# A change to a kernel

A Trainium2 kernel in raw Bass. Each change is traced through the code before it is run; then its result is given, and at the end why.

## The inputs

From the reference program:

~~~python
D_MODEL = 1024
BATCH = 1
SEQ = 2048
DEPTH = 1
DEC_BATCH = 8
DEC_SEQ = 4
PAST_LEN = 16384
PAGE_SIZE = 128
POOL_WIDTH = D_MODEL
POOL_WINDOWS = (2, 4, 8, 16)
N_POOL_GROUPS = len(POOL_WINDOWS)
POOL_GROUP_DIM = POOL_WIDTH // N_POOL_GROUPS
POOL_BUF = max(POOL_WINDOWS) - 1
RET_HEADS = 4
RET_QK_DIM = D_MODEL // RET_HEADS
RET_V_DIM = 2 * D_MODEL // RET_HEADS
RET_QK_WIDTH = RET_HEADS * RET_QK_DIM
RET_V_WIDTH = RET_HEADS * RET_V_DIM
RET_CHUNK = 128
ROPE_BASE = 10000.0
EPS = 1e-6
IN_WIDTHS = (POOL_WIDTH, POOL_WIDTH, RET_QK_WIDTH, RET_QK_WIDTH, RET_V_WIDTH, RET_V_WIDTH, 2 * D_MODEL)
IN_WIDTH = sum(IN_WIDTHS)
IN_SPLITS = tuple(int(s) for s in np.cumsum(IN_WIDTHS)[:-1])
kernel_name = "pool_retention_gated_hybrid_step"
_drawn_inputs = setup_inputs
def setup_inputs(seed: int = 0) -> dict:
    key = jax.random.key(seed)
    ks = jax.random.split(key, 16)
    f32 = jnp.float32
    nrm = jax.random.normal
    return {
        "x_prompt": nrm(ks[0], (BATCH, SEQ, D_MODEL), f32),
        "x_sample": nrm(ks[1], (DEC_BATCH, DEC_SEQ, D_MODEL), f32),
        "state_pool": nrm(ks[2], (DEPTH, DEC_BATCH, POOL_BUF, POOL_WIDTH), f32),
        "state_ret": 0.1 * nrm(ks[3], (DEPTH, DEC_BATCH, RET_HEADS, RET_QK_DIM, RET_V_DIM), f32),
        "g_norm": 1.0 + 0.02 * nrm(ks[4], (DEPTH, D_MODEL), f32),
        "w_in": nrm(ks[5], (DEPTH, D_MODEL, IN_WIDTH), f32) * D_MODEL ** -0.5,
        "b_gate": 0.02 * nrm(ks[6], (DEPTH, 2 * D_MODEL), f32),
        "w_pool_group": nrm(ks[7], (DEPTH, N_POOL_GROUPS, POOL_GROUP_DIM, POOL_GROUP_DIM), f32) * POOL_GROUP_DIM ** -0.5,
        "pool_scale": 1.0 + 0.02 * nrm(ks[8], (DEPTH, POOL_WIDTH), f32),
        "gn_ret": 1.0 + 0.02 * nrm(ks[9], (DEPTH, RET_V_WIDTH), f32),
        "w_branch_pool": nrm(ks[10], (DEPTH, POOL_WIDTH, D_MODEL), f32) * POOL_WIDTH ** -0.5,
        "w_branch_ret": nrm(ks[11], (DEPTH, RET_V_WIDTH, D_MODEL), f32) * RET_V_WIDTH ** -0.5,
        "w_out": nrm(ks[12], (DEPTH, D_MODEL, D_MODEL), f32) * D_MODEL ** -0.5,
        "g_final": 1.0 + 0.02 * nrm(ks[13], (D_MODEL,), f32),
    }
def setup_inputs(seed=0):
    import zlib
    import numpy as np
    out = dict(_drawn_inputs(seed))
    spreads = {}
    factors = {'b_gate': 8.0, 'pool_scale': 8.0, 'gn_ret': 8.0, 'g_final': 2.744}
    for name, (base, spread) in spreads.items():
        noise = np.random.default_rng([zlib.crc32(name.encode()), seed]).standard_normal(out[name].shape)
        drawn = base * np.exp(spread * noise) if base else spread * noise
        out[name] = __import__('jax').numpy.asarray(drawn.astype(out[name].dtype))
    for name, factor in factors.items():
        out[name] = (out[name] * factor).astype(out[name].dtype)
    return out
~~~

## The kernel

This version passes the check below. Parts that the changes do not touch are left out, as marked.

~~~python
from contextlib import ExitStack
import numpy as np
import concourse.bass as bass
from concourse import mybir
F32 = mybir.dt.float32
F32R = mybir.dt.float32r
ALU = mybir.AluOpType
ACT = mybir.ActivationFunctionType
P = 128
D = 1024
SEQ = 2048
T = 512
NB = SEQ // T
NT = T // P
KT = D // P
HEADS = 4
DK = 256
DV = 512
CHUNK = 256
NC = T // CHUNK
GROUPS = 4
WINDOWS = (2, 4, 8, 16)
GW = D // GROUPS
HIST = max(WINDOWS) - 1
SB = 8
ST = 4
S = SB * ST
# ... lines 28 to 31 left out
NS = 2
KH = KT // 2
PROD = 7
A11B11, A12B21, S2T2, S1T1, S3T3, S4B22, A22T4 = range(PROD)
# ... lines 36 to 49 left out
NJ = len(FIRST)
ALL = NS * NJ
# ... lines 52 to 54 left out
def kind(j):
    return JOBS[j][0]
# ... lines 57 to 60 left out
    return sum(kind(i) in kinds for i in range(j))
# ... lines 62 to 73 left out
LAST_UNITS |= {first + KT - 1: (name, 4 * p + 4) for name, pair in (("bp", (BP0, BP1)), ("out", (OUT0, OUT1)))
               for p, first in enumerate(pair)}
SROWS = 96
SCOLS = 3 * P
# ... lines 78 to 83 stand in the diff
    inv = (np.float32(10000.0) ** (-np.arange(0, DK, 2, dtype=np.float32) / np.float32(DK))).astype(np.float32)
    def angles(pos):
# ... lines 86 to 91 left out
    rope = np.zeros((HEADS, 2, NS, P, 2, 2 * T), np.float32)
    for h in range(HEADS):
        for i, scale in enumerate((g[h] ** (local + 1.0), g[h] ** -(local + 1.0) * DK ** -0.5)):
# ... lines 95 to 115 left out
    return {
        "c_rope": rope, "c_mask": mask, "c_count": count.reshape(P, -1),
        "c_ident": np.eye(P, dtype=np.float32),
        "c_sample_cos": two(dcos), "c_sample_sin": two(dsin),
        "c_sample": sample, "c_sample_decay": sample_decay, "c_sample_mask": sample_mask, "c_sample_row": row,
# ... lines 121 to 130 stand in the diff
        k = self.names[part].index(name) + 1 if name else 0
        return h * self.length["head"] + (base + k) if part == "head" else base + k
def build(nc, io):
    with ExitStack() as ctx:
        place = [16512]
        def at(name, shape, dt=F32):
# ... lines 137 to 150 left out
        base = place[0]
# ... lines 152 to 175 left out
        sm_out = at("sm_out", [SROWS, SCOLS])
# ... lines 177 to 226 left out
        stats = at("stats", [P, NT, 6])
        mean_var = at("mean_var", [P, NT, 2])
        var_eps = at("var_eps", [P, NT])
# ... lines 230 to 241 left out
        og = at("og", [P, NT, DV])
# ... lines 243 to 272 left out
        s_p = [at(f"s_p{i}", [P, 4, 2, SCOLS]) for i in range(2)]
        s_pt = at("s_pt", [S, 6, 2, SCOLS])
# ... lines 275 to 286 left out
        s_c = at("s_c", [P, HEADS, 3])
# ... lines 288 to 299 left out
        s_v = at("s_v", [P, DV], F32R)
        s_v_whole = at("s_v_whole", [S, DV])
        s_norm = at("s_norm", [S, DV])
        s_og = at("s_og", [S, DV])
# ... lines 304 to 308 left out
        s_u = at("s_u", [S, D])
        s_z = at("s_z", [S, D])
        hist_rows = at("hist_rows", [16, D])
        banks = [ctx.enter_context(nc.psum_tensor(f"bank{i}", [P, 512], F32)) for i in range(8)]
# ... lines 313 to 323 left out
        def sem(name):
            return ctx.enter_context(nc.semaphore(name))
        ident_in, consts_in, norm_b_in, fills = (
# ... lines 327 to 333 left out
        w_summed, wa_hi_done, wa_lo_done, product = (
# ... lines 335 to 337 left out
        sx_ready, sm_mm, sm_copied, sm_stored = sem("sx_ready"), sem("sm_mm"), sem("sm_copied"), sem("sm_stored")
# ... lines 339 to 341 left out
        z_sig, z_mul, g_sig = sem("z_sig"), sem("z_mul"), sem("g_sig")
# ... lines 343 to 353 left out
        o_mm, bn_done, var_ready, o_pow, bias_ready, normed = (
            sem("o_mm"), sem("bn_done"), sem("var_ready"), sem("o_pow"), sem("bias_ready"), sem("normed"))
# ... lines 356 to 366 left out
        hist_mm, hist_copied = sem("hist_mm"), sem("hist_copied")
        s_consts_in, s_late_in, s_rest_out = sem("s_consts_in"), sem("s_late_in"), sem("s_rest_out")
        s_state_in = [sem(f"s_state_in{i}") for i in range(SB)]
        s_state_out = [sem(f"s_state_out{i}") for i in range(4)]
        s_w_in = [sem(f"s_w_in{i}") for i in range(SRING)]
        s_p_in = [sem(f"s_p_in{i}") for i in range(2)]
        s_pt_in = sem("s_pt_in")
# ... lines 374 to 397 stand in the diff
        block = ctx.enter_context(nc.Block())
        def x_place(n):
# ... lines 400 to 404 left out
        def x_operand(n, i):
            buf, sums, _last = x_place(n)
# ... lines 407 to 453 left out
        def turn_scale(j):
# ... lines 455 to 460 stand in the diff
            if n >= TURNED:
# ... lines 462 to 484 left out
        def _(sp):
# ... lines 486 to 515 left out
            def weights(j):
                if j >= 2:
                    sp.wait_ge(wa_lo_done, PROD * (j - 2) + S4B22 + 1)
# ... lines 519 to 522 left out
            def rope_tables(j):
# ... lines 524 to 528 left out
                sp.dma_start(tabs[:], io["c_rope"][h, "qk".index(what), sb]).then_inc(tabs_in, 16)
            def sample_tokens():
                sp.wait_ge(x_turned, PROD * NS * PAIRS)
                sp.dma_start(sm_x[:], io["x_sample"].rearrange("q t d -> (q t) d")).then_inc(xs_in[0], 16)
# ... lines 533 to 539 stand in the diff
                if what in ("k", "v"):
                    for q in range(4):
# ... lines 542 to 546 left out
                for t in range(2):
# ... lines 548 to 554 left out
                    elif what == "z":
                        sp.wait_ge(z_mul, 2 * before(j, "z", "zp") + t + 1)
                        sp.dma_start(z_d[b, i, part], out).then_inc(c_stored[j % 2], 16)
# ... lines 558 to 563 left out
                    elif what == "gate":
                        sp.wait_ge(g_sig, 3 * before(j, "gate") + 3)
# ... lines 566 to 605 left out
            done = PROD * (ALL - 1)
# ... lines 607 to 753 left out
            for out, src in ((s_c[:], io["c_sample"][0:HEADS].rearrange("h p n -> p h n")),
# ... lines 755 to 759 left out
                sp.dma_start(out, src, allow_slow_non_contiguous=True).then_inc(s_consts_in, 16)
            def job(h, i):
# ... lines 762 to 776 stand in the diff
                    sp.dma_start(s_pt[:, i], src).then_inc(s_pt_in, 16)
            def load_states(h):
                for q in seqs:
                    if h:
                        sp.wait_ge(s_act.sem, s_act.done("head", h - 1, f"scaled{q}"))
                    src = io["state_ret"][0, q, h].rearrange("(k p) v -> p k v", p=P)
                    sp.dma_start(s_in[:, q], src).then_inc(s_state_in[q], 16)
            def load_pair(n):
                if n >= SRING:
                    sp.wait_ge(s_w_used, n - SRING + 1)
# ... lines 787 to 794 left out
                sp.dma_start(s_w[:, n % SRING, :, 0:src.shape[-1]], src.rearrange("(k p) c -> p k c", p=P))\
                    .then_inc(s_w_in[n % SRING], 16)
            load_parts(0)
            load_states(0)
            for out, src in ((s_final_g[:], io["g_final"].rearrange("(o d) -> o d", o=1).broadcast_to([S, D])),
                             (s_gate_b[:].rearrange("p g c -> p (g c)"), io["b_gate"].broadcast_to([S, 2 * D])),
                             (s_pool_s[:], io["pool_scale"].broadcast_to([S, D])),
                             (s_x[:], io["x_sample"].rearrange("q t d -> (q t) d"))):
                sp.dma_start(out, src, allow_slow_non_contiguous=True).then_inc(s_late_in, 16)
# ... lines 804 to 816 stand in the diff
        @block.gpsimd
        def _(pool):
            pool.memset(half[:], -0.5).then_inc(fills, 1)
            pool.memset(history[:], 0.0).then_inc(fills, 1)
            pool.wait_ge(fills, 1)
# ... lines 822 to 825 left out
            def x_sums(n):
                buf, sums, _last = x_place(n)
# ... lines 828 to 833 left out
            def weight_sums(j, steps):
# ... lines 835 to 841 left out
                if 1 in steps:
                    pool.wait_ge(w_summed, 4 * j + 1)
                    if j:
                        pool.wait_ge(wa_lo_done, PROD * (j - 1) + A22T4 + 1)
# ... lines 846 to 883 left out
            for b in range(NB):
                for h in range(HEADS):
                    hb = b * HEADS + h
                    for c in range(NC):
                        pool.wait_ge(var_ready, 2 * hb + c + 1)
                        w = slice(2 * c, 2 * c + 2)
                        pool.tensor_tensor(inv_std[:, w], var_eps[:, w], half[:, 0:2], ALU.pow).then_inc(o_pow, 1)
# ... lines 891 to 893 left out
            pool.sem_inc(s_pow.sem, 1)
            def inverse_std(part, h, name):
                pool.wait_ge(s_dve.sem, s_dve.done(part, h, name))
                pool.tensor_tensor(s_small[:, 1:2], s_small[:, 0:1], half[0:S, 0:1], ALU.pow).then_inc(s_pow.sem, 1)
            pool.wait_ge(s_consts_in, 16 * 7)
            pool.memset(s_ext[:, :, :, 0:1], 0.0).then_inc(fills, 1)
            pool.memset(s_y[:], 0.0).then_inc(fills, 1)
            pool.memset(s_qm[:], 0.0).then_inc(fills, 1)
            for h in range(HEADS):
                part = s_pt
# ... lines 904 to 911 stand in the diff
                for q in seqs:
                    if q == 5:
                        inverse_std("head", h, "var_eps")
                    pool.wait_ge(s_act.sem, s_act.done("head", h, f"scaled{q}"))
                    pool.dma_start(io["ret_sample"][0, q, h].rearrange("(k p) v -> p k v", p=P), s_out[:, q % 4])\
                        .then_inc(s_state_out[q % 4], 16)
            for k in range(4):
                pool.wait_ge(s_state_out[k], HEADS * (16 * SB // 4))
            pool.wait_ge(s_act.sem, s_act.done("head", HEADS - 1, "u"))
# ... lines 921 to 924 left out
            pool.wait_ge(s_dve.sem, s_dve.done("tail", 0, "final"))
            pool.dma_start(io["y_sample"].rearrange("q t d -> (q t) d"), s_x[:]).then_inc(s_rest_out, 16)
            pool.wait_ge(s_rest_out, 16 * (SB + 2))
# ... lines 928 to 930 left out
        def _(pe):
# ... lines 932 to 942 left out
            def one_product(j, i):
                n = PROD * j + i
                bank = banks[3 * (j % 2) + (0, 1, 0, 2, 0, 2, 0)[i]]
                first = i in (A11B11, A12B21, S1T1)
# ... lines 947 to 964 left out
                for k in range(KH):
                    mm = split_product(bank[:], wa_hi[:, s, k, :], wa_lo[:, s, k, :], xa_hi[:, i, k, :],
                                       xa_lo[:, i, k, :], first and k == 0, k == KH - 1, not first)
                if j >= NJ and i in (A11B11, A12B21, S1T1, S4B22):
                    mm = sample(j, i, s)
                mm.then_inc(product, 1)
            def sample(j, i, s):
# ... lines 972 to 982 stand in the diff
                    mm = pe.matmul(out, x, wa_lo[:, s, k, :], start=False, stop=k == KH - 1, skip_group_check=True)
# ... lines 984 to 1038 left out
            def scores(hb):
# ... lines 1040 to 1054 left out
            def update(hb, c):
# ... lines 1056 to 1067 left out
            def output(hb, c):
                s, b, h = hb % 2, hb // HEADS, hb % HEADS
                cross = c or b
                first = out_bank(hb, c)
# ... lines 1072 to 1116 left out
            def group(b, g):
# ... lines 1118 to 1120 left out
                if g == 0:
                    pe.wait_ge(normed, 4 * (b + 1) * HEADS)
# ... lines 1123 to 1140 left out
            def project(b, p, kts):
                outs = ((0, 1, 6, 7), (2, 3, 4, 5))[p]
                pe.wait_ge(m_gated, KT * b + 4 * p + 4)
                for kt in kts:
# ... lines 1145 to 1147 left out
                    for i, out in enumerate(outs):
                        w = slice(i * P, (i + 1) * P)
                        mm = split_product(banks[out][:, :], m_hi[:, kt, w], m_lo[:, kt, w], w_hi[:, u % RING, :],
                                           w_lo[:, u % RING, :], kt == 0, kt == KT - 1)
                        if kt == KT - 1:
                            mm.then_inc(out_mm, 1)
# ... lines 1154 to 1160 stand in the diff
            for b in range(NB):
                for h in range(HEADS):
                    hb = b * HEADS + h
                    update(hb, 0)
# ... lines 1165 to 1190 left out
            pe.sem_inc(s_mm.sem, s_mm.credit)
            def wait(part, h, name, steps=s_dve):
                pe.wait_ge(steps.sem, steps.done(part, h, name))
# ... lines 1194 to 1199 left out
            def unit(n, k, bank, lhs, first, last, at_col=0, width=512):
                if k % 2 == 0:
                    pe.wait_ge(s_w_in[n % SRING], 16 * (n // SRING + 1))
# ... lines 1203 to 1207 left out
                for k in range(KT):
                    unit(n0 + k // 2, k, bank, lhs[:, k, :], k == 0, k == KT - 1)
# ... lines 1210 to 1217 stand in the diff
                    mm = pe.matmul(banks[0][0:S, 0:S], s_qkt[:, 2 + a, :], s_qkt[:, a, :], start=a == 0, stop=a == 1)
                mm.then_inc(s_mm.sem, 1)
# ... lines 1220 to 1222 left out
                if kt % 4 == 3:
                    mm.then_inc(hist_mm, 1)
# ... lines 1225 to 1235 stand in the diff
                    for a in range(2):
                        mm = pe.matmul(banks[((4, 5), (7, 0))[q % 2][a]][:, :], s_km[:, q, a * P:(a + 1) * P], s_v[:],
                                       start=True, stop=True)
                    mm.then_inc(s_mm.sem, 1)
                for q in seqs:
                    pe.wait_ge(s_state_in[q], h * 16 + 16)
                    for a in range(2):
                        mm = pe.matmul(banks[1][0:S, :], s_qm[:, a, q * S:(q + 1) * S], s_in[:, q, a, :],
                                       start=False, stop=q == SB - 1 and a == 1)
                    if q == SB - 1:
                        mm.then_inc(s_mm.sem, 1)
                    if q:
                        update(q - 1)
# ... lines 1249 to 1258 stand in the diff
            for g in range(GROUPS):
                for k in range(2):
                    unit(SMIX + g, k, (1, 7)[g // 2], s_pool[:, 2 * g + k].rearrange("p q t -> p (q t)"),
                         k == 0, k == 1, (g % 2) * GW, GW)
            wait("tail", 0, "gated1")
            transposes(0, s_mix[:], KT).then_inc(s_mm.sem, 1)
            wait("tail", 0, "pg_t", s_act)
            panel(SBP, 4, s_pgt)
            panel(SBP + 4, 5, s_pgt)
            wait("tail", 0, "m_added1")
            transposes(6, s_g[:, 0:2].rearrange("p g c -> p (g c)"), KT).then_inc(s_mm.sem, 1)
            wait("tail", 0, "m_t", s_act)
# ... lines 1271 to 1273 left out
        def _(act):
            def squares(n):
                _buf, sums, last = x_place(n)
# ... lines 1277 to 1285 left out
            def x_high(n, i):
                act.wait_ge(x_turned, PROD * n + i + 1)
                act.activation(xa_hi[:, i, :, n * P:(n + 1) * P], banks[1 + i][:].rearrange("p (k t) -> p k t", k=KH),
                               ACT.Copy).then_inc(x_hi_done, 1)
# ... lines 1290 to 1346 left out
            def gate(j, t, e):
# ... lines 1348 to 1351 left out
            def z_sigmoid(j, t):
# ... lines 1353 to 1358 left out
                act.activation(tmp[t][:], c_out[:, j % 2, t], ACT.Sigmoid).then_inc(z_sig, 1)
            def turn_high(j, q):
                n = 4 * before(j, "k", "v") + q
                turned_free(act, n)
                act.wait_ge(turn_mm, n + 1)
                act.activation(turned[:, n % TURNED, 0].rearrange("p i d -> p (i d)"), banks[turn_bank(j, q)][:], ACT.Copy,
                               scale=turn_scale(j)).then_inc(turn_hi, 1)
            def rope_high(j, t):
                act.wait_ge(rope_done, 2 * before(j, "q", "k") + t + 1)
                act.activation(qk_high[t][:], c_out[:, j % 2, t], ACT.Copy).then_inc(qk_hi_done, 1)
            def sample_tokens(i):
# ... lines 1370 to 1372 left out
                if i == 3:
                    act.wait_ge(x_pow, NS * PAIRS + 1)
                    act.activation(sm_n[:], sm_x[:], ACT.Copy, scale=x_inv[0:S, 0:1]).then_inc(x_normed, 1)
                if i == 6:
# ... lines 1377 to 1379 left out
                    for k in (0, 2):
                        act.activation(sx[:, :, k * S:(k + 1) * S], sm_t[:], ACT.Copy).then_inc(x_copied, 1)
# ... lines 1382 to 1388 left out
                    if n == PAIRS - 1 and i < SLOTS:
                        weight_high(i)
# ... lines 1391 to 1402 stand in the diff
                    if kind(j) == "gate":
                        if i == S2T2:
                            gate(j, 0, 0)
                        if i == S4B22:
# ... lines 1407 to 1418 left out
                    if j == NJ - 1:
# ... lines 1420 to 1433 stand in the diff
                act.wait_ge(raw_in[u % RAW], 16 * (u // RAW + 1))
                if u >= RING:
# ... lines 1436 to 1438 left out
                act.activation(w_hi[:, u % RING, 0:width], raw[:, u % RAW, 0:width], ACT.Copy).then_inc(w_hi_done, 1)
# ... lines 1440 to 1442 left out
            def state_high(hb, c):
# ... lines 1444 to 1452 left out
                act.activation(st_hi[:], state[:, hb % HEADS], ACT.Copy).then_inc(st_hi_done, 1)
            def scores_high(hb, c):
                act.wait_ge(sc_masked, 2 * hb + c + 1)
                act.activation(sc_hi[:, c, :], sc[:, c, :], ACT.Copy).then_inc(sc_hi_done, 1)
            def normalize(hb, c):
# ... lines 1458 to 1460 left out
                for t in range(2):
                    i = 2 * c + t
                    act.activation(og[:, i, :], banks[out_bank(hb, c) + t][:], ACT.Identity, scale=inv_std[:, i:i + 1],
                                   bias=norm_bias[:, i:i + 1]).then_inc(normed, 1)
# ... lines 1465 to 1545 left out
            act.sem_inc(s_act.sem, s_act.credit)
            def do(out, in_, func=ACT.Copy, **k):
                act.activation(out, in_, func, **k).then_inc(s_act.sem, 1)
            def wait(part, h, name, steps=s_dve):
                act.wait_ge(steps.sem, steps.done(part, h, name))
            def used(n):
                act.wait_ge(s_w_used, n)
            def scaled(h, q):
                wait("head", h, f"new{q}_1")
                n = SB * h + q
# ... lines 1556 to 1563 stand in the diff
                do(s_qkt[:].rearrange("p s t -> p (s t)"), banks[7][:, 0:4 * S])
# ... lines 1565 to 1584 stand in the diff
            wait("tail", 0, "pg_t", s_mm)
            do(s_pgt[:].rearrange("p k t -> p (k t)"), banks[0][:, 0:KT * S])
            wait("tail", 0, "m_t", s_mm)
            do(s_mt[:].rearrange("p k t -> p (k t)"), banks[6][:, 0:KT * S])
            wait("tail", 0, "x1")
            do(s_sq[:], s_x[:], ACT.Square, accum_out=s_small[:, 2:3])
        @block.vector
        def _(dve):
            def tt(out, a, b_, op, s):
                return dve.tensor_tensor(out, a, b_, op).then_inc(s, 1)
            def x_variance(n):
# ... lines 1596 to 1599 left out
                dve.tensor_scalar(x_var[:, w], x_sum[:, w], 1.0 / D, EPS, ALU.mult, ALU.add).then_inc(x_var_ready, 1)
# ... lines 1601 to 1608 left out
            def x_sums(n):
                buf, sums, _last = x_place(n)
# ... lines 1611 to 1653 left out
            def rope(j, t, steps):
# ... lines 1655 to 1674 left out
            def windows(j, t):
# ... lines 1676 to 1704 left out
                first = sb == 0 and t == 0
# ... lines 1706 to 1713 left out
            def turn_low(j, q):
                n = 4 * before(j, "k", "v") + q
                turned_free(dve, n)
                dve.wait_ge(turn_hi, n + 1)
                dve.scalar_tensor_tensor(out=turned[:, n % TURNED, 1].rearrange("p i d -> p (i d)"),
                                         in0=banks[turn_bank(j, q)][:], scalar=turn_scale(j),
                                         in1=turned[:, n % TURNED, 0].rearrange("p i d -> p (i d)").bitcast(F32),
                                         op0=ALU.mult, op1=ALU.subtract).then_inc(turn_lo, 1)
# ... lines 1722 to 1753 left out
            for j in range(ALL):
                for i in range(PROD):
                    evict(j, i)
                    weight_low(PROD * j + i + SLOTS)
                    if j and kind(j - 1) in ("q", "k") and i < 2:
# ... lines 1759 to 1766 stand in the diff
                    if kind(j) in ("q", "k") and i >= S4B22:
                        rope(j, 0, (i - S4B22,))
                    if i == S4B22 and kind(j) == "u":
# ... lines 1770 to 1880 left out
            def merge(b, p):
                for c in range(5):
                    d = 4 * p + c
                    if c < 4:
                        dve.wait_ge(bp_mm, KT * b + d + 1)
                        dve.wait_ge(sg_arrived[d // 2], 16 * (2 * b + 2))
                        part = sg[:, d // 2, d % 2, :]
# ... lines 1888 to 1906 left out
            def final(b):
# ... lines 1908 to 1994 left out
            dve.sem_inc(s_dve.sem, s_dve.credit)
            def st(out, a, b_, op):
                dve.tensor_tensor(out, a, b_, op).then_inc(s_dve.sem, 1)
            def stt(out, in0, scalar, in1, op0, op1):
                dve.scalar_tensor_tensor(out=out, in0=in0, scalar=scalar, in1=in1, op0=op0, op1=op1)\
                    .then_inc(s_dve.sem, 1)
            def wait(part, h, name, steps=s_dve):
                dve.wait_ge(steps.sem, steps.done(part, h, name))
            dve.wait_ge(s_consts_in, 16 * 7)
            dve.wait_ge(fills, 3)
            wait("once", 0, "hist", s_mm)
            for k in range(2):
                for_hist = banks[5 + k][:, 0:4 * SB * HIST].rearrange("p (k q r) -> p k q r", k=4, q=SB)
                dve.tensor_copy(s_ext[:, 4 * k:4 * k + 4, :, 1:16], for_hist).then_inc(s_dve.sem, 1)
            for k in range(2):
                dve.wait_ge(hist_mm, k + 1)
                dve.tensor_copy(hist_rows[:, k * 512:(k + 1) * 512], banks[2 + k][0:16, :]).then_inc(hist_copied, 1)
# ... lines 2012 to 2037 stand in the diff
                    st(s_k[w, :], k[w, :], s_k[w, :].bitcast(F32), ALU.subtract)
                wait("head", h, "k_low1")
                for q in seqs:
                    dve.tensor_scalar(s_km[:, q, :], s_k[:].bitcast(F32),
                                      s_row[:, q:q + 1], None, ALU.mult).then_inc(s_dve.sem, 1)
                wait("head", h, "qk_t", s_act)
                own = s_qm[:].rearrange("p a (q r) -> p a q r", r=S + ST)[:, :, :, 0:ST]
                dve.tensor_copy(own, s_qkt[:, 0:2, :].rearrange("p a (q t) -> p a q t", t=ST)).then_inc(s_dve.sem, 1)
                wait("head", h, "scores", s_mm)
# ... lines 2047 to 2054 stand in the diff
                        st(s_in[:, q, a, :], banks[((4, 5), (7, 0))[q % 2][a]][:], s_in[:, q, a, :], ALU.add)
                for q in range(6):
                    add_update(q)
                wait("head", h, "o", s_mm)
                dve.bn_stats(s_small[:, 8:14], banks[1][0:S, :]).then_inc(s_dve.sem, 1)
                wait("head", h, "stats")
                dve.bn_aggr(s_small[:, 6:8], s_small[:, 8:14]).then_inc(s_dve.sem, 1)
                wait("head", h, "mean_var")
# ... lines 2063 to 2068 stand in the diff
                stt(s_small[:, 4:5], s_small[:, 6:7], -1.0, s_small[:, 3:4], ALU.mult, ALU.mult)
                for q in (6, 7):
                    add_update(q)
                wait("head", h, "z_sig", s_act)
                rest = s_pt
                og = s_og[:].rearrange("p (j c) -> p j c", j=2)
                st(og, rest[:, 0:2, 0, P:], og, ALU.mult)
# ... lines 2076 to 2084 stand in the diff
                if h == 0:
                    dve.wait_ge(s_late_in, 16 * 4)
                g = s_g[:, h, :].rearrange("p (j c) -> p j c", j=2)
                st(g, rest[:, 4:6, 0, P:], s_gate_b[:, h, :].rearrange("p (j c) -> p j c", j=2), ALU.add)
                for p in range(2):
                    w = slice(p * 512, (p + 1) * 512)
                    used(4 * h + 2 * p + 2)
                    if p == 0 and h:
                        wait("head", h - 1, "y1")
                    st(s_y[:, w], banks[2 + p][0:S, :], s_y[:, w], ALU.add)
            wait("tail", 0, "u_t", s_mm)
            dve.tensor_copy(s_ext[:, :, :, 16:20], banks[6][:, 0:KT * S].rearrange("p (k q t) -> p k q t", k=KT, t=ST))\
                .then_inc(s_dve.sem, 1)
            src, dst, valid = s_ext, s_wa, 0
            for g in range(GROUPS):
                wait("tail", 0, f"window{g - 1}" if g else "u_t")
# ... lines 2101 to 2104 left out
            for g in range(GROUPS):
                k = slice(2 * g, 2 * g + 2)
                wait("tail", 0, f"window{GROUPS - 1}")
                stt(s_pool[:, k], (s_wa, s_wb)[g % 2][:, k, :, 16:20], 1.0 / WINDOWS[g], s_ext[:, k, :, 16:20],
                    ALU.mult, ALU.subtract)
            for p in range(2):
                w = slice(p * 512, (p + 1) * 512)
                wait("tail", 0, f"gate{2 + p}", s_act)
                wait("tail", 0, None)
# ... lines 2114 to 2157 left out
~~~

## The check

Each version is built for the chip and then run in the instruction-level simulator with its race detector on. The run must end, and the outputs must be finite and agree with the reference within bounds. A version can fail by a data race, a semaphore race, a deadlock, NaN or inf, wrong values, a read of memory that it has not written, or a refusal by the build. The simulator fills memory that was never written with NaN and refuses most reads of bytes that still belong to an earlier tile.

## Change 1, to the kernel above

~~~diff
--- before.py
+++ after.py
@@ -78,6 +78,11 @@
 SRING = 6
 SQ, SV0, SK, SV1, SZP, SU, SZ0, SZ1 = range(8)
 SMIX, SBP, SOUT, SPAIRS = 16, 20, 28, 36
+MM_FRONT = ["qk_t", "scores"]
+ACT_FRONT = ["k_high", "qk_t", "v_whole", "v_high"]
+DVE_SUMS = ["p_sum0", "p_sum1"]
+DVE_ROPE = [f"rope{k}" for k in range(6)]
+DVE_FRONT = ["k_low0", "k_low1"] + [f"km{q}" for q in range(SB)] + ["qm", "masked", "v_low"]
 def gammas():
     return 1.0 - 2.0 ** (-5.0 - np.arange(HEADS, dtype=np.float64))
 def shape_constants():
@@ -121,10 +126,12 @@
     }
 class Steps:
     credit = 1
-    def __init__(self, sem, once, head, tail):
-        self.sem, self.names = sem, {"once": once, "head": head, "tail": tail}
+    def __init__(self, sem, once, head, tail, front=()):
+        self.sem, self.names, self.front = sem, {"once": once, "head": head, "tail": tail}, front
         self.length = {k: len(v) for k, v in self.names.items()}
     def done(self, part, h, name):
+        if part == "head" and name in self.front:
+            part, h = ("head", h - 1) if h else ("once", 0)
         base = 1 + (0 if part == "once" else self.length["once"])
         if part == "tail":
             base += HEADS * self.length["head"]
@@ -374,24 +381,22 @@
         s_w_used, s_pt_sum = sem("s_w_used"), sem("s_pt_sum")
         seqs = range(SB)
         s_pow = Steps(sem("s_pow"), [], ["o"], ["out"])
-        s_mm = Steps(sem("s_mm"), ["hist"],
-                     ["qk_t", "scores"] + [f"update{q}" for q in range(6)] + ["o", "update6", "update7", "og_t"],
-                     ["u_t", "pg_t", "m_t"])
-        s_act = Steps(sem("s_act"), [],
-                      ["k_high", "qk_t", "v_whole", "v_high"] + [f"scaled{q}" for q in range(5)]
-                      + ["normed"] + [f"scaled{q}" for q in range(5, SB)] + ["z_sig", "u", "zp_sig"],
-                      ["gate0", "gate1", "gate2", "gate3", "pg_t", "m_t", "squared"])
-        s_dve = Steps(sem("s_dve"), ["hist0", "hist1"],
-                      ["p_sum0", "p_sum1"] + [f"rope{k}" for k in range(6)] + ["k_low0", "k_low1"]
-                      + [f"km{q}" for q in seqs]
-                      + ["qm", "masked", "v_low"] + [f"new{q}_{a}" for q in range(6) for a in range(2)]
-                      + ["stats", "mean_var", "var", "var_eps", "scale", "bias"]
+        s_mm = Steps(sem("s_mm"), ["hist"] + MM_FRONT,
+                     [f"update{q}" for q in range(6)] + ["o", "update6", "update7", "og_t"] + MM_FRONT,
+                     ["u_t", "pg_t", "m_t"], MM_FRONT)
+        s_act = Steps(sem("s_act"), ACT_FRONT,
+                      [f"scaled{q}" for q in range(5)] + ["z_sig", "u", "zp_sig", "normed"]
+                      + [f"scaled{q}" for q in range(5, SB)] + ACT_FRONT,
+                      ["gate0", "gate1", "gate2", "gate3", "pg_t", "m_t", "squared"], ACT_FRONT)
+        s_dve = Steps(sem("s_dve"), ["hist0", "hist1"] + DVE_SUMS + DVE_ROPE + DVE_FRONT,
+                      [f"new{q}_{a}" for q in range(6) for a in range(2)]
+                      + ["stats", "mean_var", "var", "var_eps"] + DVE_SUMS + ["scale", "bias"]
                       + [f"new{q}_{a}" for q in (6, 7) for a in range(2)]
-                      + ["z_silu", "og", "og_t", "zp_silu", "gate", "y0", "y1"],
+                      + ["z_silu", "og"] + DVE_ROPE + ["og_t"] + DVE_FRONT + ["zp_silu", "gate", "y0", "y1"],
                       ["u_t"] + [f"window{k}" for k in range(GROUPS)] + [f"pooled{g}" for g in range(GROUPS)]
                       + ["gate_y0", "gate_y1",
                          "mixed0", "mixed1", "gated0", "gated1", "m_gated0", "m_added0", "m_gated1", "m_added1",
-                         "x0", "x1", "var", "final"])
+                         "x0", "x1", "var", "final"], DVE_SUMS + DVE_ROPE + DVE_FRONT)
         w_in = io["w_in"][0]
         gamma = gammas()
         last_h = NB * HEADS
@@ -455,6 +460,8 @@
             return float(gamma[JOBS[j][1]] ** CHUNK) if kind(j) == "k" else 1.0
         def turn_bank(j, q):
             return 6 + q % 2 if j < NJ else 7
+        def turn_slot(j):
+            return 2 if j <= NJ else 1
         def turned_free(engine, n):
             if n >= 4 * before(NJ, "k", "v"):
                 new_operands(engine, NJ)
@@ -533,7 +540,7 @@
                 sp.dma_start(sm_g[:], io["g_norm"][0].rearrange("(k p) -> p k", p=P),
                              allow_slow_non_contiguous=True).then_inc(xs_in[0], 16)
             def store_sample(j):
-                sp.wait_ge(sm_copied, 2 * (j - NJ) + 2)
+                sp.wait_ge(sm_copied, j - NJ + 1)
                 sp.dma_start(sp_d[j - NJ], sm_out[:]).then_inc(sm_stored, 16)
             def store(j):
                 what, i, part = JOBS[j]
@@ -762,15 +769,15 @@
                 return sp_d[2 * HEADS - 1 + 8 * h + i][0:2 * S].rearrange("(r t) c -> t r c", r=2)
             def load_parts(h):
                 if h >= 2:
-                    sp.wait_ge(s_dve.sem, s_dve.done("head", h - 1, None))
-                    sp.wait_ge(s_act.sem, s_act.done("head", h - 1, None))
+                    sp.wait_ge(s_dve.sem, s_dve.done("head", h - 2, "v_low"))
+                    sp.wait_ge(s_act.sem, s_act.done("head", h - 2, "v_high"))
                 for i, part in enumerate((SQ, SK, SV0, SV1)):
                     for c in range(COPIES):
                         sp.dma_start(s_p[h % 2][c * S:(c + 1) * S, i], job(h, part)).then_inc(s_p_in[h % 2], 16)
             def load_rest(h):
                 if h:
                     sp.wait_ge(s_dve.sem, s_dve.done("head", h - 1, "gate"))
-                    sp.wait_ge(s_act.sem, s_act.done("head", h, None))
+                    sp.wait_ge(s_act.sem, s_act.done("head", h - 1, "zp_sig"))
                 gates = [sp_d[g if g < 2 * HEADS - 1 else NJ - 1][0:2 * S].rearrange("(r t) c -> t r c", r=2)
                          for g in (2 * h, 2 * h + 1)]
                 for i, src in enumerate((job(h, SZ0), job(h, SZ1), job(h, SZP), job(h, SU), *gates)):
@@ -804,13 +811,15 @@
             sp.dma_start(io["pool_sample"][0][:, 0:HIST - ST, :], io["state_pool"][0][:, ST:HIST, :])\
                 .then_inc(state_stored, 16)
             load_rest(0)
-            for n in range(4):
+            for n in range(SRING):
                 load_pair(n)
+            load_parts(1)
             for h in range(1, HEADS):
-                load_parts(h)
                 load_states(h)
+                if h + 1 < HEADS:
+                    load_parts(h + 1)
                 load_rest(h)
-                for n in range(4 * h, 4 * h + 4):
+                for n in range(4 * h + SRING - 4, min(4 * h + SRING, SMIX)):
                     load_pair(n)
             for n in range(SMIX, SPAIRS):
                 load_pair(n)
@@ -904,8 +913,9 @@
                 pool.wait_ge(s_pt_in, 16 * 6 * (h + 1))
                 pool.tensor_tensor(part[:, :, 0], part[:, :, 0], part[:, :, 1], ALU.add).then_inc(s_pt_sum, 1)
                 pool.wait_ge(s_pt_sum, 2 * h + 1)
-                pool.tensor_tensor(part[:, :, 0, 2 * P:], part[:, :, 0, 2 * P:], part[:, :, 0, 0:P], ALU.add)\
-                    .then_inc(s_pt_sum, 1)
+                both = part[:, :, 0, P:].rearrange("p n (j c) -> p n j c", j=2)
+                first = part[:, :, 0, 0:P].rearrange("p n (j c) -> p n j c", j=1).broadcast_to([S, 6, 2, P])
+                pool.tensor_tensor(both, both, first, ALU.add).then_inc(s_pt_sum, 1)
                 if h == 0:
                     pool.wait_ge(hist_copied, 2)
                     pool.dma_start(io["pool_prompt"][0, 0], hist_rows[1:16, :]).then_inc(s_rest_out, 16)
@@ -972,11 +982,9 @@
                 n = j - NJ
                 if i == A11B11:
                     pe.wait_ge(sx_ready, 1)
-                    if n:
-                        pe.wait_ge(sm_copied, 2 * n)
-                if i == A12B21:
-                    pe.wait_ge(sm_copied, 2 * n + 1)
-                out = banks[6][0:SROWS, 0:P] if i in (A11B11, A12B21) else banks[6][0:SROWS, P:2 * P]
+                    pe.wait_ge(sm_copied, n)
+                c = {A11B11: 0, A12B21: 1}.get(i, 2)
+                out = banks[6][0:SROWS, c * P:(c + 1) * P]
                 for k in range(KH):
                     x = sx[:, k + (0 if i in (A11B11, S1T1) else KH), :]
                     pe.matmul(out, x, wa_hi[:, s, k, :], start=i == A11B11 and k == 0, stop=False, skip_group_check=True)
@@ -1154,7 +1162,7 @@
                     if kt < KT - 1:
                         mm.then_inc(unit_used, 1)
             pe.wait_ge(turn_lo, 4 * before(ALL, "k", "v"))
-            pe.wait_ge(sm_copied, 2 * NJ)
+            pe.wait_ge(sm_copied, NJ)
             scores(0)
             for done in (c11_done, c12_done, c21_done, c22_done):
                 pe.wait_ge(done, ALL)
@@ -1210,8 +1218,9 @@
             pe.wait_ge(out_squared, KT * NB)
             pe.wait_ge(s_consts_in, 16 * 7)
             def front(h):
-                pe.wait_ge(fills, 5)
                 wait("head", h, "rope5")
+                if h:
+                    wait("head", h - 1, "new7_1")
                 transposes(7, s_qk[0:S].rearrange("p s a f -> p (s a f)"), 4).then_inc(s_mm.sem, 1)
                 wait("head", h, "qk_t", s_act)
                 for a in range(2):
@@ -1225,11 +1234,14 @@
             for k in range(2):
                 mm = transposes(5 + k, s_old[:, k * 512:(k + 1) * 512], 4)
             mm.then_inc(s_mm.sem, 1)
-            wait("once", 0, "hist1")
+            pe.wait_ge(hist_copied, 2)
+            front(0)
+            pe.wait_ge(fills, 5)
             for h in range(HEADS):
-                front(h)
-                wait("head", h, "masked")
+                wait("head", h, "v_low")
                 wait("head", h, "v_whole", s_act)
+                if h:
+                    wait("head", h - 1, "normed", s_act)
                 pe.matmul(banks[1][0:S, :], s_sc[:], s_v_whole[:], start=True, stop=False)
                 def update(q):
                     wait("head", h, f"new{q - 2}_1" if q >= 2 else "v_low")
@@ -1249,10 +1261,15 @@
                 update(SB - 1)
                 wait("head", h, "og")
                 transposes(6, s_og[:], 4).then_inc(s_mm.sem, 1)
+                if h + 1 < HEADS:
+                    front(h + 1)
                 wait("head", h, "og_t")
                 for p in range(2):
+                    if h:
+                        wait("head", h - 1, f"y{p}")
                     for v in range(4):
                         unit(4 * h + 2 * p + v // 2, v, 2 + p, s_ogt[:, v, :], v == 0, v == 3)
+            pe.sem_inc(s_mm.sem, len(MM_FRONT))
             wait("head", HEADS - 1, "u", s_act)
             transposes(6, s_u[:], KT).then_inc(s_mm.sem, 1)
             wait("tail", 0, f"pooled{GROUPS - 1}")
@@ -1391,12 +1408,18 @@
             act.wait_ge(consts_in, 16 * 4)
             for j in range(ALL):
                 for i in range(PROD):
+                    if j >= NJ and i == A22T4:
+                        act.wait_ge(product, PROD * j + S4B22 + 1)
+                        if j > NJ:
+                            act.wait_ge(sm_stored, 16 * (j - NJ))
+                        act.activation(sm_out[:], banks[6][0:SROWS, 0:SCOLS], ACT.Copy).then_inc(sm_copied, 1)
                     evict(j, i)
                     weight_high(PROD * j + i + SLOTS)
                     if i == 0 and j and kind(j - 1) in ("z", "zp"):
                         z_sigmoid(j - 1, 1)
-                    if j and kind(j - 1) in ("k", "v") and 2 <= i < 6:
-                        turn_high(j - 1, i - 2)
+                    q = i - turn_slot(j)
+                    if j and kind(j - 1) in ("k", "v") and 0 <= q < 4:
+                        turn_high(j - 1, q)
                     for t in range(2):
                         if i == 2 * t and j and kind(j - 1) in ("q", "k"):
                             rope_high(j - 1, t)
@@ -1420,14 +1443,6 @@
                         x_new_high(i)
                     if j == NJ - 2:
                         sample_tokens(i)
-                    if j >= NJ and i == A11B11:
-                        act.wait_ge(product, PROD * j + A11B11 + 1)
-                        if j > NJ:
-                            act.wait_ge(sm_stored, 16 * (j - NJ))
-                        act.activation(sm_out[:, 0:P], banks[6][0:SROWS, 0:P], ACT.Copy).then_inc(sm_copied, 1)
-                    if j >= NJ and i == A22T4:
-                        act.wait_ge(product, PROD * j + S4B22 + 1)
-                        act.activation(sm_out[:, P:], banks[6][0:SROWS, 0:2 * P], ACT.Copy).then_inc(sm_copied, 1)
             def high(u):
                 if u >= NB * UB:
                     return
@@ -1556,8 +1571,7 @@
                 if n >= 4:
                     act.wait_ge(s_state_out[q % 4], 16 * (n // 4))
                 do(s_out[:, q % 4], s_in[:, q], scale=s_decay[:, h:h + 1])
-            act.wait_ge(s_consts_in, 16 * 7)
-            for h in range(HEADS):
+            def front(h):
                 wait("head", h, "rope5")
                 do(s_k[:], s_qk[:, 1].rearrange("p a f -> p (a f)"))
                 wait("head", h, "qk_t", s_mm)
@@ -1565,20 +1579,26 @@
                 v = s_p[h % 2][:, 2:4, 0, P:]
                 do(s_v_whole[:].rearrange("p (j c) -> p j c", j=2), v[0:S], scale=s_c[0:S, h, 0:1])
                 do(s_v[:].rearrange("p (j c) -> p j c", j=2), v, scale=s_c[:, h, 0:1])
+            act.wait_ge(s_consts_in, 16 * 7)
+            front(0)
+            for h in range(HEADS):
                 for q in range(5):
                     scaled(h, q)
+                act.wait_ge(s_pt_sum, 2 * h + 2)
+                part = s_pt
+                if h:
+                    wait("head", h - 1, "og_t", s_mm)
+                do(s_og[:].rearrange("p (j c) -> p j c", j=2), part[:, 0:2, 0, P:], ACT.Sigmoid)
+                w = slice(h * GW, (h + 1) * GW)
+                do(s_u[:, w], part[:, 3, 0, P:])
+                do(s_z[:, w], part[:, 2, 0, P:], ACT.Sigmoid)
                 wait("head", h, "bias")
                 do(s_norm[:], banks[1][0:S, :], ACT.Identity, scale=s_small[:, 3:4], bias=s_small[:, 4:5])
                 for q in range(5, SB):
                     scaled(h, q)
-                act.wait_ge(s_pt_sum, 2 * h + 2)
-                part = s_pt
-                if h:
-                    wait("head", h - 1, "og")
-                do(s_og[:].rearrange("p (j c) -> p j c", j=2), part[:, 0:2, 0, P:], ACT.Sigmoid)
-                w = slice(h * GW, (h + 1) * GW)
-                do(s_u[:, w], part[:, 3, 0, P:])
-                do(s_z[:, w], part[:, 2, 0, P:], ACT.Sigmoid)
+                if h + 1 < HEADS:
+                    front(h + 1)
+            act.sem_inc(s_act.sem, len(ACT_FRONT))
             for k in range(4):
                 wait("head", HEADS - 1, "gate")
                 do(s_g[:, k, :], s_g[:, k, :], ACT.Sigmoid)
@@ -1759,8 +1779,9 @@
                         rope(j - 1, 1, (i,))
                     if i == A11B11 and j and kind(j - 1) == "u":
                         windows(j - 1, 1)
-                    if j and kind(j - 1) in ("k", "v") and 2 <= i < 6:
-                        turn_low(j - 1, i - 2)
+                    q = i - turn_slot(j)
+                    if j and kind(j - 1) in ("k", "v") and 0 <= q < 4:
+                        turn_low(j - 1, q)
                     for t in range(2):
                         if j and (kind(j - 1), i) in (("q", 2 + 2 * t), ("k", 3 + 2 * t)):
                             rope_low(j - 1, t)
@@ -2012,26 +2033,30 @@
             dve.wait_ge(fills, 5)
             def used(n):
                 dve.wait_ge(s_w_used, n)
-            for h in range(HEADS):
+            def sums(h):
                 part = s_p[h % 2]
                 dve.wait_ge(s_p_in[h % 2], 16 * 4 * COPIES * (h // 2 + 1))
-                if h == 0:
-                    dve.wait_ge(s_consts_in, 16 * 7)
-                else:
-                    wait("head", h - 1, "qk_t", s_mm)
-                    wait("head", h - 1, "v_high", s_act)
                 st(part[:, :, 0], part[:, :, 0], part[:, :, 1], ALU.add)
                 wait("head", h, "p_sum0")
-                st(part[:, :, 0, 2 * P:], part[:, :, 0, 2 * P:], part[:, :, 0, 0:P], ALU.add)
+                both = part[:, :, 0, P:].rearrange("p n (j c) -> p n j c", j=2)
+                first = part[:, :, 0, 0:P].rearrange("p n (j c) -> p n j c", j=1).broadcast_to([P, 4, 2, P])
+                st(both, both, first, ALU.add)
+            def ropes(h):
+                if h:
+                    wait("head", h - 1, "qk_t", s_mm)
+                    wait("head", h - 1, "k_high", s_act)
                 wait("head", h, "p_sum1")
-                qk = part[:, 0:2, 0, P:].rearrange("p s (a f) -> p s a f", a=2)
+                qk = s_p[h % 2][:, 0:2, 0, P:].rearrange("p s (a f) -> p s a f", a=2)
                 for k, (a, t) in enumerate(((0, s_cos), (1, s_sin), (0, s_sin), (1, s_cos))):
                     st(s_rot[:, k], qk[:, :, a, :], t[:], ALU.mult)
                 wait("head", h, "rope3")
                 st(s_qk[:, :, 0, :], s_rot[:, 0], s_rot[:, 1], ALU.subtract)
                 st(s_qk[:, :, 1, :], s_rot[:, 2], s_rot[:, 3], ALU.add)
+            def front(h):
                 wait("head", h, "rope5")
                 wait("head", h, "k_high", s_act)
+                if h:
+                    wait("head", h - 1, "update7", s_mm)
                 k = s_qk[:, 1].rearrange("p a f -> p (a f)")
                 for c in (1, 3):
                     w = slice(c * S, (c + 1) * S)
@@ -2047,8 +2072,13 @@
                 st(s_sc[:], banks[0][0:S, 0:S], s_mask[:], ALU.mult)
                 wait("head", h, "v_high", s_act)
                 w = slice(2 * S, 4 * S)
-                stt(s_v[w, :].rearrange("p (j c) -> p j c", j=2), part[w, 2:4, 0, P:], s_c[w, h, 0:1],
+                stt(s_v[w, :].rearrange("p (j c) -> p j c", j=2), s_p[h % 2][w, 2:4, 0, P:], s_c[w, h, 0:1],
                     s_v[w, :].bitcast(F32).rearrange("p (j c) -> p j c", j=2), ALU.mult, ALU.subtract)
+            dve.wait_ge(s_consts_in, 16 * 7)
+            sums(0)
+            ropes(0)
+            front(0)
+            for h in range(HEADS):
                 def add_update(q):
                     wait("head", h, f"update{q}", s_mm)
                     for a in range(2):
@@ -2063,6 +2093,10 @@
                 st(s_small[:, 5:6], s_small[:, 7:8], s_c[0:S, h, 2:3], ALU.mult)
                 wait("head", h, "var")
                 dve.tensor_scalar(s_small[:, 0:1], s_small[:, 5:6], EPS, None, ALU.add).then_inc(s_dve.sem, 1)
+                if h + 1 < HEADS:
+                    sums(h + 1)
+                else:
+                    dve.sem_inc(s_dve.sem, len(DVE_SUMS))
                 wait("head", h, "o", s_pow)
                 st(s_small[:, 3:4], s_small[:, 1:2], s_c[0:S, h, 1:2], ALU.mult)
                 wait("head", h, "scale")
@@ -2076,9 +2110,17 @@
                 wait("head", h, "z_silu")
                 wait("head", h, "normed", s_act)
                 st(s_og[:], s_norm[:], s_og[:], ALU.mult)
+                if h + 1 < HEADS:
+                    ropes(h + 1)
+                else:
+                    dve.sem_inc(s_dve.sem, len(DVE_ROPE))
                 wait("head", h, "og_t", s_mm)
                 st(s_ogt[:], banks[6][:, 0:4 * S].rearrange("p (k t) -> p k t", t=S),
                    ret_g[:, h, :].rearrange("p (k o) -> p k o", o=1).broadcast_to([P, 4, S]), ALU.mult)
+                if h + 1 < HEADS:
+                    front(h + 1)
+                else:
+                    dve.sem_inc(s_dve.sem, len(DVE_FRONT))
                 wait("head", h, "zp_sig", s_act)
                 w = slice(h * GW, (h + 1) * GW)
                 st(s_z[:, w], rest[:, 2, 0, P:], s_z[:, w], ALU.mult)
~~~

### Trace

1. Hunks in order.
- Name lists `MM_FRONT` (2), `ACT_FRONT` (4), `DVE_SUMS` (2), `DVE_ROPE` (6), `DVE_FRONT` (13). `Steps.done` maps a front name of head h to the list of head h-1, or to "once" for h = 0.
- New orders for `s_mm`, `s_act`, `s_dve`.
- `turn_slot(j)`: turns start at i = 2 for j <= NJ, else at i = 1.
- `store_sample`: `sm_copied` counts one per job.
- `load_parts`, `load_rest` waits re-expressed; SP order changed, six pairs up front, `load_parts(1)` early.
- Pool and DVE sums add columns 0:P to both P:2P and 2P:3P.
- PE `sample`: three column groups of bank 6, one ACT copy of `0:SCOLS` at A22T4.
- PE, ACT and DVE `front(h + 1)` moved inside head h; `sem_inc` stands in for the last head.

2. Counts. `done` = 1 + once + h·length + index + 1.
- `s_mm`: once 3, head 12. PE per head: update0..5, o, update6, update7, og_t, front = 12.
- `s_act`: once 4, head 16: scaled0..4, z_sig, u, zp_sig, normed, scaled5..7, front. The code matches.
- `s_dve`: once 23, head 12+4+2+2+4+2+6+1+13+4 = 50, in code order.

3. Bank 6 in `sample`. Only A11B11 at k = 0 has `start=True`. The Trainium skill, "PSUM — Partial Sum Buffer", says this clears the written bits of the bank over the written quadrants, and later groups on disjoint columns overwrite first. A11B11 fills 0:128, A12B21 128:256, S1T1 plus S4B22 256:384. Call these a, b, c. Old copy: a, a+b, c; the sums added column group 0 to group 2, giving a+b and c+a. New copy: a, b, c; adding a to both gives a+b and c+a. Values agree. `pe.wait_ge(sm_copied, n)` holds job n's start until copy n-1; ACT's copy waits `product >= PROD*j + 6` and `sm_stored`. For j >= NJ `turn_bank` is 7. Any turns of job NJ-1 would use bank 6 during job NJ; its kind is not printed, and slot 2 is unchanged there.

4. `turn_slot` = 1: `turn_high(j-1, 0)` at i = 1 waits `turn_mm`. PE's placement of the turn matmuls is left out, so no verdict rests on it.

5. `load_parts(h)`, h = 2: overwrites `s_p[0]`. Readers of head 0: DVE up to v_low, ACT v_whole and v_high. Waits: `done("head", 0, "v_low")` = once value 24, `v_high` = 5. Both closed. `load_rest(h)`: the last `s_pt` readers are DVE up to "gate" and ACT up to zp_sig of h-1; both are waited on.

6. SP order against deadlock, h = 1: `load_states(1)` needs scaled0..7 of head 0; `load_parts(2)` needs once values; `load_rest(1)` needs gate(0), which follows DVE `front(1)`, needing `s_p[1]` loaded earlier. Pairs 6..9 need `s_w_used` 1..4, units of head 0. For h = 3: range(14, 16). All pairs 0..15 are issued. DVE `sums(2)` in head 1 needs `load_parts(2)`, issued before `load_rest(1)`. No cycle there.

7. Engine cycle? ACT head h: z_sig waits `s_pt_sum` 2h+2; Pool's sum precedes its scaled waits and needs `load_rest(h)`, which needs gate(h-1). DVE gate(h-1) waits zp_sig(h-1), earlier on ACT. ACT front(h+1) waits rope5(h+1), DVE ropes after og(h), which needs normed(h), earlier on ACT. PE: og_t(h), then front(h+1): waits rope5, new7_1(h), ACT qk_t. DVE front(h+1): k_high, update7, ACT qk_t, scores, v_high. All are reachable. Pool `inverse_std` at q = 5 needs scaled4 and var_eps; ACT's scaled(h, 4) waits `s_state_out[0]` for the store of q = 0, issued earlier. No hang.

8. Same-engine reads after `sem_inc`. Last head: `dve.sem_inc(s_dve.sem, 2)` follows the var_eps instruction, which carries its own +1. The Trainium skill, "PSUM — Partial Sum Buffer", says a sequencer-only semaphore op fires once earlier instructions are dispatched, not completed. Numbers for h = 3: head base = 1+23+150 = 174; var = 189, var_eps = 190. DVE runs `wait var` (>= 189), issues the `tensor_scalar` into `s_small[:, 0:1]`, then adds 2 at once. The semaphore can go 189 → 191 before the var_eps write completes. Pool's `pool.wait_ge(s_dve.sem, s_dve.done(part, h, name))` for "var_eps" wants 190, and either the `sem_inc` or the instruction's increment can meet it. Pool then reads `s_small[:, 0:1]`. Is there a wait between the `tensor_scalar` and the `sem_inc`? The diff shows `else: dve.sem_inc(...)` directly after it, with none. The wait is met by different increments.

9. The other stand-ins share the shape. `sem_inc(6)` follows og (200): value 199 → 205 meets PE's wait on "og" before `s_og` is written. `sem_inc(13)` follows og_t, meeting PE's wait on "og_t". `act.sem_inc(4)` follows scaled7, which Pool waits on before storing `s_out`. `pe.sem_inc(2)` follows units whose increments go elsewhere; og_t(3) is already known complete through `wait og_t` on DVE, so that one is ordered. The passing code's `sem_inc` credits come before any counted instruction and do not test this pattern.

10. Earlier hazards in the tail section, which run before h = 3.
- `s_sc`, `s_v_whole`, `s_v`: ACT front(h+1) writes after PE qk_t(h+1), which follows update7 on PE in matmul order; `s_k` write waits only rope5(h+1). `s_k` readers: DVE k_low(h) and km(h), before rope5 on DVE, and DVE waited on update(h), which PE ran after v_low(h) completed. Closed.
- `s_v` write comes after `wait qk_t s_mm`. Closed.
- Bank 7: transposes wait `new7_1` of h-1. Bank 0 scores follow the same wait; masked(h) read was waited via v_low. Closed.
- Bank 1: start waits normed(h-1), which follows bias and so stats.
- `s_qkt` write by ACT: readers qm(h) and scores(h) are ordered through new7_1 and PE order.
- `s_qk` write in ropes waits PE qk_t and ACT k_high; k_low reads are earlier on DVE, completed via the update chain.
- `s_og` sigmoid waits PE og_t(h-1), which waited og. `s_norm` write waits bias(h), after DVE waited PE og_t(h-1).
- Banks 2, 3: `hist_copied` 2, then `y{p}` waits. The dropped `hist1` wait is covered by rope5(0), later on the DVE counter.
- `s_qm`, `s_km` writes wait update7, after "o".
- Bank 7 updates in head h+1 follow ACT's qk_t read through v_whole.

11. Weighing. No earlier fault shows in the printed lines; step 4 is undecided. The first fault met is in head 3: the unordered `dve.sem_inc` after var_eps lets Pool's wait for 190 pass on either increment. The read of `s_small[:, 0:1]` that follows would be a data race, but it is the consequence of the ambiguous wait. The forecast is a semaphore race; a simulator that orders `sem_inc` behind earlier instructions of its engine would let the version pass.

Verdict before the run: it fails with a semaphore race (chance of passing: 30 in 100).

### Result

The version failed with a semaphore race.

~~~text
SemaphoreRace: Pool (I-3415) waits for semaphore $253 s_dve >= 190, which can be met by DVE (I-30827) (incremented it to 185), DVE (I-30828) (incremented it to 186), DVE (I-30830) (incremented it to 187), DVE (I-30832) (incremented it to 188), DVE (I-30834) (incremented it to 189), DVE (I-30836) (incremented it to 190) and also by DVE (I-30827) (incremented it to 185), DVE (I-30828) (incremented it to 186), DVE (I-30830) (incremented it to 187), DVE (I-30832) (incremented it to 188), DVE (I-30834) (incremented it to 189), DVE (I-30837) (incremented it to 192): on hardware the wait may pass after either.
~~~

## Trying a fix

Steps 8 and 9 already found this: I-30836 is the `var_eps` write to 190, I-30837 is `dve.sem_inc(s_dve.sem, len(DVE_SUMS))`, shown at 192. Each stand-in needs a wait for its engine's preceding counted step; `og`, `og_t` and `scaled7` share the slip. PE's is already ordered.

~~~diff
--- before.py
+++ after.py
@@ -1599,4 +1599,5 @@
                 if h + 1 < HEADS:
                     front(h + 1)
+            wait("head", HEADS - 1, f"scaled{SB - 1}", s_act)
             act.sem_inc(s_act.sem, len(ACT_FRONT))
             for k in range(4):
@@ -2097,4 +2098,5 @@
                     sums(h + 1)
                 else:
+                    wait("head", h, "var_eps")
                     dve.sem_inc(s_dve.sem, len(DVE_SUMS))
                 wait("head", h, "o", s_pow)
@@ -2114,4 +2116,5 @@
                     ropes(h + 1)
                 else:
+                    wait("head", h, "og")
                     dve.sem_inc(s_dve.sem, len(DVE_ROPE))
                 wait("head", h, "og_t", s_mm)
@@ -2121,4 +2124,5 @@
                     front(h + 1)
                 else:
+                    wait("head", h, "og_t")
                     dve.sem_inc(s_dve.sem, len(DVE_FRONT))
                 wait("head", h, "zp_sig", s_act)
~~~

Each stand-in now follows the completion of every increment that a wait for 190, 200, 207 or `scaled7` counts, so it can no longer meet those waits in their place. The counts and totals stay the same. Each new wait is for an instruction already issued on the same engine, so it adds no cycle. The remaining risk is a second fault that the first one hid, in the unprinted turn matmuls or the tail. Chance of passing: 80 in 100.

The patched version passed the check.

The run confirms that the four waits remove the reported race and that no second fault shows in the check; the patched version was not run on a chip. It cures the fault. No run tested the `og`, `og_t` and `scaled7` hunks alone. The first two DVE stand-ins could instead follow the existing waits on `s_pow` "o" and `s_mm` "og_t" (not run).

## Why change 1 failed

The rule comes from the Trainium skill, "PSUM — Partial Sum Buffer": semaphore ops run on the sequencer, which waits only for earlier instructions to be dispatched, so such an increment is no completion signal. A chip could compute the inverse standard deviation from a stale value (not run). In the passing kernel `dve.sem_inc(s_dve.sem, s_dve.credit)` precedes the counted steps and only supplies the base 1, and the next counted step after "var_eps" follows DVE's wait for Pool's result.

The trace in hindsight. Step 8 decided it, and its counts hold. One detail of step 10 is false: it lists `s_sc` among the buffers that ACT's `front` writes, but DVE's `front` writes it (`st(s_sc[:], banks[0][0:S, 0:S], s_mask[:], ALU.mult)`), after PE's "scores". That write still comes after the previous head's read of `s_sc` on PE, so the step's conclusion stands. Step 9's further faults, the +6, +13 and ACT +4 stand-ins, were not reported and not run separately; the patched version puts a wait before each of the three and leaves the PE +2 as it was. Steps 3 and 4 rested on left-out lines (the kind of job NJ-1, PE's turn matmuls); the patched version keeps those edits, and the simulator finds no fault there. Step 11's doubt is settled: the simulator does not order `sem_inc` behind an earlier compute instruction of its engine with no wait or drain between.

To carry over. When a change pads a step counter with `sem_inc` for skipped work, check every wait on that counter that does not count the padding. The padding is safe when it is ordered after the wait, or after the increments that the wait counts; ordered after neither, it can meet the count early.
